# A change to a kernel

A Trainium2 kernel in raw Bass. Each change is traced through the code before it is run; then its result is given, and at the end why.

## The inputs

From the reference program:

~~~python
D_MODEL = 1024
BATCH = 1
SEQ = 2048
DEPTH = 1
DEC_BATCH = 8
DEC_SEQ = 1
PAST_LEN = 4096
PAGE_SIZE = 128
N_META = 16
D_MIX = D_MODEL
D_ATT = D_MIX // 2
D_RNN = D_MIX - D_ATT
HEAD_DIM = 64
N_ATT_HEADS = D_ATT // HEAD_DIM
N_RNN_BLOCKS = 8
RNN_BLOCK = D_RNN // N_RNN_BLOCKS
RNN_CONV = 4
RG_C = 8.0
D_FF = 11 * D_MODEL // 4
FFN_CONV = 3
Q_BLOCK = 128
EPS = 1e-6
ATT_SCALE = HEAD_DIM ** -0.5
FORGET_BIAS_LO = 2.0
FORGET_BIAS_HI = 6.0
D_IN = 3 * D_ATT + N_ATT_HEADS + 2 * D_RNN
SPLIT_IDX = (D_ATT, 2 * D_ATT, 3 * D_ATT, 3 * D_ATT + N_ATT_HEADS, 3 * D_ATT + N_ATT_HEADS + D_RNN)
kernel_name = 'fox_rglru_hymba_decode_step'
~~~

The reference program's inputs, by name, type and shape:

~~~text
x_prompt: float32 [1, 2048, 1024]
x_sample: float32 [8, 1, 1024]
cache_k: float32 [1, 320, 128, 8, 64]
cache_v: float32 [1, 320, 128, 8, 64]
cache_logf: float32 [1, 320, 128, 8]
state_rnn_h: float32 [1, 8, 512]
state_rnn_conv: float32 [1, 8, 3, 512]
state_ffn_conv: float32 [1, 8, 2, 2816]
page_table: int32 [8, 32]
meta_tokens: float32 [16, 1024]
norm_mix: float32 [1, 1024]
w_in: float32 [1, 1024, 2568]
b_forget: float32 [1, 8]
rnn_conv_w: float32 [1, 4, 512]
rnn_conv_b: float32 [1, 512]
w_rg_a: float32 [1, 8, 64, 64]
b_rg_a: float32 [1, 512]
w_rg_x: float32 [1, 8, 64, 64]
b_rg_x: float32 [1, 512]
rg_lambda: float32 [1, 512]
norm_att_out: float32 [1, 512]
norm_rnn_out: float32 [1, 512]
w_out: float32 [1, 1024, 1024]
norm_ffn: float32 [1, 1024]
w_ffn_up: float32 [1, 1024, 5632]
ffn_conv_w: float32 [1, 3, 2816]
ffn_conv_b: float32 [1, 2816]
w_ffn_down: float32 [1, 2816, 1024]
norm_final: float32 [1024]
~~~

## The kernel

This version passes the check below. Parts that the changes do not touch are left out, as marked.

~~~python
from contextlib import ExitStack
import numpy as np
import concourse.bass as bass
from concourse import mybir
F32 = mybir.dt.float32
F32R = mybir.dt.float32r
BF16 = mybir.dt.bfloat16
I32 = mybir.dt.int32
ALU = mybir.AluOpType
ACT = mybir.ActivationFunctionType
AX = mybir.AxisListType
P = 128
# ... lines 13 to 16 left out
NH = 8
# ... lines 18 to 31 left out
NS = 8
# ... lines 33 to 42 left out
NPG = NS * PAGES
# ... lines 44 to 51 left out
def inner_landed(f):
    return 16 * (f // NGR) + 16 + (32 * 4 * NS + 16 if f % NGR >= 3 else 0)
# ... lines 54 to 62 left out
        self.at, self.per, self.base = self.base + self.k, per, self.base + self.k + i * per
# ... lines 64 to 161 left out
def build(nc, a, out):
    ctx = ExitStack()
    with ctx:
# ... lines 165 to 177 left out
        mixT = dram("mixT", (DM, TP))
        x2T = dram("x2T", (DM, TP))
        gT = dram("gT", (DFF, TP))
        qrow = dram("qrow", (NS, DATT))
# ... lines 182 to 188 left out
        prior = sb("prior", [P, P], F32)
# ... lines 190 to 192 left out
        rstate = sb("rstate", [P, 4, 3, NS], F32)
# ... lines 194 to 240 left out
        cb = sb("cb", [P, NS, 1 + PAGES, NH], F32, m2)
        od = sb("od", [P, DATT], F32, m2)
        cnew = sb("cnew", [P, NS, NH], F32, m2)
# ... lines 244 to 281 left out
        fstate = sb("fstate", [P, FC, 2, NS], F32, m3)
# ... lines 283 to 316 left out
        over = sb("over", [P, 6 * KC * P + 4 * P + FC * 4 + FC * 2 * NS + TP + TP + 2 + TP + 2 + 4 * BW + 2 * P - 6 * BW - 2 * FH * P
# ... lines 318 to 367 left out
        phase_end = sem("phase_end")
# ... lines 369 to 377 left out
        va_ld = [sem("va_ld0"), sem("va_ld1")]
# ... lines 379 to 382 left out
        nt = sem("nt")
        na = sem("na")
        sT = sem("sT")
        ex = sem("ex")
        pv = sem("pv")
        dec = x_pad
        rd = sem("rd")
        rd_ld = sem("rd_ld")
        on = sem("on")
        ao_st = [sem("ao_st0"), sem("ao_st1")]
# ... lines 393 to 396 left out
        kpp = sem("kpp")
        kd = sem("kd")
        kf = sem("kf")
        mr = sem("mr")
        de = sem("de")
        dn = sem("dn")
        vd = sem("vd")
        df = sem("df")
        od_s = sem("od_s")
        av = sem("av")
        at_s = sem("at_s")
# ... lines 408 to 420 left out
        mix_at = [32 * 4 * NS + 16] * 8 + [24 * NH + 16, 24 * NH + 32]
# ... lines 422 to 456 left out
        def _(e):
            for s in (*x_st, *t_st, *z_st, r_st, r_gate, r_act, r_y, t_pe, t_ev, pv, kf, df, vd, mr, *ao_st, od_s,
                      at_s, *tt_st, tt_ev, *go_st, gcv, tt_pe, y_tp, y_tk):
# ... lines 460 to 473 left out
            e.dma_start(xin[NMETA:NMETA + NS, 0], a["x_sample"][:, 0, :]).then_inc(x_last, 16)
# ... lines 475 to 509 left out
            def fetch_keys(s, g):
                e.wait_ge(kpp, 16 * s + g - 3)
                e.sem_inc(go, 1)
                fetch_pages("cache_k", Kpg, kg_ld, s, g)
            def fetch_cached_values(s, g):
                e.wait_ge(vd, 16 * s + g + 1)
                e.sem_inc(go, 1)
                fetch_pages("cache_v", Vpg, vg_ld, s, g)
            def sync_head(i, u, order, more):
                for what, n in order:
                    if what == "k" and n < 8 + 8 * min(more, 1) + 8 * (more > 1) and more:
                        fetch_keys(i + 1 + n // 16, n % 16)
                    if what == "v" and n < (20 if more else 16):
                        fetch_cached_values(i + n // 16, n % 16)
                    if what == "values" and more:
                        e.wait_ge(pv, 51 * i + 1)
                        e.sem_inc(go, 1)
                        fetch_values(i + 1, 1 - u)
                    if what == "head" and more > 1:
                        e.wait_ge(prep, 7 * i + 14)
                        e.sem_inc(go, 1)
                        e.wait_ge(dec, i + 3)
                        e.sem_inc(go, 1)
                        fetch_head(i + 2)
                    if what == "query" and more > 1:
                        e.wait_ge(kf, 4 * i + 5)
                        e.sem_inc(go, 1)
                        fetch_query(i + 2, u)
            for st in z_st:
                e.wait_ge(st, 128 + 32 + 1)
            e.wait_ge(f_st, 80)
            e.wait_ge(g_mm, 5 * (NIN - 1))
            e.dma_start(K0[0:HD], kT[0:HD, :]).then_inc(st_ld, 16)
            e.dma_start(K0[HD:P], kT[0:HD, :]).then_inc(st_ld, 16)
            e.dma_start(pgid[:], a["page_table"]).then_inc(pg_ld, 16)
            e.dma_start(pgcol[:], a["page_column"]).then_inc(pg_ld, 16)
            e.wait_ge(r_sc, 4)
            e.dma_start(Qst[0:HD], qT[0:HD, :]).then_inc(st_ld, 16)
            e.dma_start(Qst[HD:P], qT[0:HD, :]).then_inc(st_ld, 16)
            e.wait_ge(r_y, 5)
            e.dma_start(mixT[DM - P:DM, :], RX[:, 3:3 + TP]).then_inc(r_st, 16)
            e.wait_ge(c_att2, 1)
            e.dma_start(Kst2[HD + 2:HD + 4], decayT[:, 0, :]).then_inc(x_first, 16)
            e.wait_ge(pg_ld, 32)
            def fetch_first_keys(g):
                if g >= 4:
                    e.wait_ge(kpp, g - 3)
                fetch_pages("cache_k", Kpg, kg_ld, 0, g)
            e.wait_ge(g_mm, 5 * NIN)
            for g in range(2):
                fetch_first_keys(g)
            e.wait_ge(t_ev, 49)
            e.wait_ge(t_pe, 53)
            fetch_query(0, 0)
            for g in range(2, 4):
                fetch_first_keys(g)
            e.wait_ge(phase_end, 4)
            e.dma_start(cnew[:].rearrange("p s h -> p (s h)"),
                        out["logf_sample"][0, :, 0].rearrange("s h -> (s h)").partition_broadcast(P)).then_inc(lf_ld, 16)
            e.wait_ge(c_att, 1)
            fetch_values(0, 0)
            e.sem_inc(vd, 3)
            for g in range(4, 8):
                fetch_first_keys(g)
            e.wait_ge(prep, 7)
            e.wait_ge(dec, 2)
            e.wait_ge(c_att2, 4)
            fetch_head(1)
            for g in range(8, PAGES // 2):
                fetch_first_keys(g)
                if g == 8:
                    fetch_query(1, 1)
            e.wait_ge(lf_tp, 16)
            e.wait_ge(c_att, 2)
            for g in range(4):
                fetch_cached_values(0, g)
            for g in range(4):
                fetch_keys(1, g)
            sync_head(0, 0, load_order(True, False), 2)
            for ii in range(2):
                for v in range(2):
                    sync_head(2 * ii + 1 + v, 1 - v, load_order(False, False), 2)
# ... lines 592 to 598 stand in the diff
            def fetch_norm(n):
                src = mixT.rearrange("(k p) n -> p k n", p=P)
                if n == 9:
                    e.dma_start(MF[:, 0:4, 9 * HB:TPR], src[:, 0:4, 9 * HB:TPR]).then_inc(mix_ld[n], 16)
                    e.dma_start(MF[:, 4:8, 9 * HB:TP], src[:, 4:8, 9 * HB:TP]).then_inc(mix_ld[n], 16)
                else:
                    e.dma_start(MF[:, :, cols(n, HB)], src[:, :, cols(n, HB)]).then_inc(mix_ld[n], 16)
            def fetch_x2_rows(n, half):
                b, s = n - 10, n % NRS
                src = x2T.rearrange("(k p) n -> p k n", p=P)
                if half == 0 and n >= 10 + NRS:
                    if (n - NRS) % 2 == 0:
                        e.wait_ge(nst, 10 + (n - NRS - 10) // 2 + 1)
                    else:
                        e.wait_ge(nlo, 10 + (n - NRS - 11) // 2 + 1)
                e.wait_ge(xs_st[b // 2], 16 * (4 * half + 4))
                e.dma_start(NR[:, s, 4 * half:4 * half + 4], src[:, 4 * half:4 * half + 4, cols(b, HB)])\
                    .then_inc(nr_ld[s], 16)
            def fetch_first_residual(k):
                m, j, s = k % 2, k // 2, k % NB
                if k >= NB:
                    e.wait_ge(xs_st[s], 16)
                    e.wait_ge(x2_acc, NT + k - NB + 1)
                e.dma_start(XS[:, s], xT[m * P:(m + 1) * P, cols(j)]).then_inc(xs_ld[s], 16)
            def fetch_residual(m):
                for j in range(NB):
                    e.wait_ge(xs_st[j], 16 * m)
                    e.wait_ge(x2_acc, NT + 5 * (m - 1) + j + 1)
                    e.dma_start(XS[:, j], xT[m * P:(m + 1) * P, cols(j)]).then_inc(xs_ld[j], 16)
            fetch_norm(0)
            fetch_v(0, 0)
            fetch_norm(1)
            fetch_norm(2)
            fetch_v(1, 1)
            for n in range(3, 5):
                fetch_norm(n)
# ... lines 635 to 640 stand in the diff
            e.wait_ge(v_lo, 1)
            fetch_v(2, 0)
            e.wait_ge(v_lo, 2)
            fetch_v(3, 1)
            for k in range(7, 10):
                fetch_first_residual(k)
            e.dma_start(ftab[:], a["ffn_table"]).then_inc(c_ld, 16)
            e.dma_start(fstate[:], a["ffn_state"]).then_inc(c_ld, 16)
            for m in range(2, 8):
                fetch_residual(m)
                e.wait_ge(v_lo, m + 1)
                fetch_v(m + 2, m % 2)
                if m == 5:
                    for n in range(10, 10 + NRS):
                        fetch_x2_rows(n, 0)
            for n in range(10, 20):
                if n >= 10 + NRS:
                    fetch_x2_rows(n, 0)
                fetch_x2_rows(n, 1)
            with e.Fori(1, FC) as f:
                for u in range(2):
                    e.wait_ge(v_lo, 2 * f + 7 + u)
                    e.dma_start(VR[:, u], a["w_up"][f, u]).then_inc(v_ld[u], 16)
            e.wait_ge(v_lo, 52)
            e.wait_ge(u_mm, 5 * 51)
            def fetch_down(n, oc, h):
                if not (isinstance(n, int) and n < 2):
                    e.wait_ge(d_lo, n - 1)
                e.dma_start(DR[:, h], a["w_down"][oc, h]).then_inc(dr_ld[h], 16)
            def fetch_inner(j, q):
                f = FH * j + q
                if j == 0:
                    for st in go_st:
                        e.wait_ge(st, 16 * NB * (q + 1) + 1)
                if f >= NGR:
                    e.wait_ge(gg_lo, f - NGR + 1)
                e.dma_start(GR[f % NGR], gT[2 * q * P:(2 * q + 2) * P, cols(j)].rearrange("(k p) n -> p k n", p=P))\
                    .then_inc(gr_ld[f % NGR], 16)
            def fetch_x2(n, oc, j, v):
                if not (isinstance(n, int) and n < 2):
                    e.wait_ge(y_tp, n)
                e.dma_start(YX[:, v], x2T[bass.ds(oc * P, P), cols(j)]).then_inc(yx_ld[v], 16)
            fetch_inner(0, 0)
            fetch_down(0, 0, 0)
            for q in range(1, 3):
                fetch_inner(0, q)
            e.wait_ge(u_mm, 5 * 52)
            fetch_inner(0, 3)
            fetch_down(1, 0, 1)
            for q in range(4, NGR):
                fetch_inner(0, q)
            for j in range(NB):
                def sync_pair(i, last=False, fills=((), (), (), ())):
                    n, oc = 16 * j + 4 * i, 2 * i
                    ahead = not (last and j == NB - 1)
                    for c in range(4):
                        if c < 2:
                            fetch_down(n + c + 2, oc + 1, c)
                        elif ahead:
                            fetch_down(n + c + 2, 0 if last else oc + 2, c - 2)
                        if c == 1:
                            fetch_x2(8 * j + oc + 1, oc + 1, j, 1)
                        if c == 3 and ahead:
                            fetch_x2(8 * j + oc + 2, 0 if last else oc + 2, j + 1 if last else j, 0)
                        if j < NB - 1:
                            for q in fills[c]:
                                fetch_inner(j + 1, q)
                if j == 0:
                    fetch_down(2, 1, 0)
                    fetch_inner(0, 7)
                    fetch_x2(0, 0, 0, 0)
                    fetch_inner(0, 8)
                    fetch_down(3, 1, 1)
                    for q in range(9, FH):
                        fetch_inner(0, q)
                    fetch_x2(1, 1, 0, 1)
                    e.dma_start(gfin[:], a["norm_final"][0].partition_broadcast(P)).then_inc(nf_ld, 16)
                    fetch_down(4, 2, 0)
                    fetch_down(5, 2, 1)
                    fetch_x2(2, 2, 0, 0)
# ... lines 721 to 727 left out
        def _(e):
# ... lines 729 to 773 left out
            e.sem_inc(phase_end, 1)
# ... lines 775 to 808 left out
            def pool_products(s, v, first, last):
                for g in range(first, last):
# ... lines 811 to 813 left out
                    if done > 3:
                        e.wait_ge(kd, done - 3)
                    if done:
                        e.wait_ge(kpp, done)
                    e.sem_inc(go, 1)
                    e.tensor_tensor(prod[:, g % 4], Kpg[:, g % 4], qb[:, v].unsqueeze(1).to_broadcast([P, 2, DATT]),
                                    ALU.mult).then_inc(kpp, 1)
            pool_products(0, 0, 0, 2)
            e.wait_ge(kpp, 2)
            e.wait_ge(phase_end, 4)
# ... lines 824 to 833 left out
            e.wait_ge(kpp, 4)
# ... lines 835 to 838 left out
            e.wait_ge(kpp, 8)
# ... lines 840 to 842 left out
            e.wait_ge(kpp, 16)
# ... lines 844 to 858 left out
            def pool_head(i, v, more=True):
                e.wait_ge(pv, 51 * i + 1)
                e.wait_ge(kpp, 16 * i + 20)
# ... lines 862 to 864 left out
                e.wait_ge(kpp, 16 * i + 26)
# ... lines 866 to 875 left out
            e.wait_ge(kpp, 16 * NS)
            e.wait_ge(prep, 7 * NH)
            e.sem_inc(phase_end, 1)
            e.wait_ge(phase_end, 8)
# ... lines 880 to 963 left out
        def _(e):
# ... lines 965 to 1001 left out
            e.dma_start(rh0[:, :, 0:NS], a["rnn_h"]).then_inc(c_ld, 16)
# ... lines 1003 to 1011 left out
            def store_pair(c, forget=False):
                for j in range(NB):
# ... lines 1014 to 1017 left out
                    if forget and j == 2:
# ... lines 1019 to 1021 left out
                        e.dma_start(out["logf_sample"][0, :, 0, :], FL[NMETA:NMETA + NS, 16]).then_inc(f_st, 16)
# ... lines 1023 to 1025 left out
                e.dma_start(out["rnn_conv_sample"][0][:, 2, bass.ds(c * P, P)],
                            TS[NMETA:NMETA + NS, 0, 0]).then_inc(t_st[0], 16)
# ... lines 1028 to 1043 left out
            def take_rows(ev, slot, stored, j, kv, c):
# ... lines 1045 to 1055 left out
                if j == NB - 1:
                    e.dma_start(one_k[kv][:, f], TS[NMETA:NMETA + NS, slot, 3]).then_inc(t_st[slot], 16)
            def take_states(ev, slot, stored, c):
# ... lines 1059 to 1064 left out
                e.dma_start(out["rnn_h_sample"][0][:, f], TS[1:1 + NS, slot, 0]).then_inc(t_st[slot], 16)
            for i in range(2):
# ... lines 1067 to 1072 left out
                for u in range(2):
# ... lines 1074 to 1090 left out
                    e.dma_start(qrow[:, bass.ds(c * P, P)], TS[NMETA:NMETA + NS, slot, 0]).then_inc(t_st[slot], 16)
# ... lines 1092 to 1133 left out
            e.sem_inc(phase_end, 1)
            e.wait_ge(phase_end, 4)
            e.sem_inc(ex, 4)
# ... lines 1137 to 1139 left out
                    e.activation(xtp[:, 512 * b:512 * b + 512], PS[:, b, :], ACT.Copy).then_inc(lf_ev, 1)
                for b in range(2):
                    e.wait_ge(lf_tp, 8 * g + b + 3)
                    e.activation(earlier[:, 512 * b:512 * b + 512], PS[:, 4 + b, :], ACT.Copy).then_inc(lf_ev, 1)
                for b in range(2):
                    e.wait_ge(lf_tp, 8 * g + b + 5)
                    e.activation(earlT[:, 512 * b:512 * b + 512], PS[:, 6 + b, :], ACT.Copy).then_inc(lf_ev, 1)
                for b in range(2):
                    e.wait_ge(lf_tp, 8 * g + b + 7)
                    e.activation(cwith[:, 4 * b:4 * b + 4, 4 * g:4 * g + 4],
                                 PS[:, 4 + b, :].rearrange("p (h s g) -> p h s g", h=4, g=PAGES), ACT.Copy).then_inc(lf_ev, 1)
            def sample_exp(s, v):
                e.wait_ge(kf, 4 * s + 5)
                e.sem_inc(go, 1)
                e.activation(sc[:, v], sc[:, v], ACT.Exp).then_inc(de, 1)
            def maxima_row(i, v, g):
                w = min(512, TP - 512 * g)
                e.wait_ge(nt, 5 * i + g + 1)
                e.activation(QA[HD:HD + 2, v, 512 * g:512 * g + w], PS[HD:HD + 2, 3 - g % 2, 0:w], ACT.Copy)\
                    .then_inc(na, 1)
            for g in range(NB):
                maxima_row(0, 0, g)
            def evict(i, u, j):
                w = BW if j < NB - 1 else LASTP
                e.wait_ge(pv, 51 * i + ENDS[j] + 2)
                if j == 0:
                    e.wait_ge(ao_st[u], 8 * (i - u) + 1)
                e.activation(AO[0:HD + 1, u, j * BW:j * BW + w], PS[0:HD + 1, 4 + (u + j) % 2, 0:w], ACT.Copy)\
                    .then_inc(on, 1)
            def row_out(i, u, blocks):
                e.wait_ge(on, 5 * i + blocks + 5)
                w = min(blocks * BW, TPR)
                rows = w // (DEN_W if blocks == NB else 26)
                e.dma_start(RD[0:rows, 0, 0:w // rows], AO[HD:HD + 1, u, 0:w].rearrange("o (p n) -> o p n", p=rows))\
                    .then_inc(rd_ld, 16)
            def turned_out(i, blocks):
                e.wait_ge(rd, 3 * i + 1)
                w = min(blocks * BW, TPR)
                rows = w // (DEN_W if blocks == NB else 26)
                e.dma_start(rdenT[bass.ds(i, 1), 0:w].rearrange("o (p n) -> (o p) n", p=rows), RD[0:rows, 1, 0:w // rows])\
                    .then_inc(rd_ld, 16)
            def spread(i, blocks):
                e.wait_ge(rd_ld, 48 * i + 32)
                w = min(blocks * BW, TPR)
                e.dma_start(rden[0:HD, 0:w], rdenT[bass.ds(i, 1), 0:w].rearrange("o n -> (o n)").partition_broadcast(HD))\
                    .then_inc(rd_ld, 16)
            def store_out(i, u, blocks):
                e.wait_ge(rd, 3 * i + 3)
                w = min(blocks * BW, TPR)
                e.dma_start(mixT[bass.ds(i * HD, HD), 0:w], AO[0:HD, u, 0:w]).then_inc(ao_st[u], 16)
            def store_last():
                e.wait_ge(on, 5 * NH + 5)
                e.dma_start(mixT[(NH - 1) * HD:NH * HD, (NB - 1) * BW:TPR], AO[0:HD, 1, (NB - 1) * BW:TPR])\
                    .then_inc(ao_st[1], 16)
            def act_head(i, u, plan):
                for t, (j, kt, q0, n, kr) in enumerate(TILES):
                    e.wait_ge(sT, 51 * i + t + 1)
                    if t >= 3:
                        e.wait_ge(pv, 51 * i + t - 1)
                    e.activation(PT[0:kr, t % 3, 0:n], PS[0:kr, (u + t) % 2, 0:n], ACT.Exp, scale=0.125).then_inc(ex, 1)
                    for what, n in plan[t - 1] if t else ():
                        if what == "row":
                            maxima_row(i + 1, 1 - u, n)
                        if what == "exps":
                            sample_exp(i + n, (u + n) % 2)
                        h, v, blocks = (i, u, NB - 1) if n else (i - 1, 1 - u, NB)
                        if what == "evict":
                            evict(i, u, n)
                        if what == "evict last":
                            evict(i - 1, 1 - u, NB - 1)
                        if what == "row out":
                            row_out(h, v, blocks)
                        if what == "turned":
                            turned_out(h, blocks)
                        if what == "spread":
                            spread(h, blocks)
                        if what == "store":
                            store_out(h, v, blocks)
            act_head(0, 0, PLANS[0])
            for ii in range(3):
# ... lines 1220 to 1233 stand in the diff
                    e.wait_ge(na_s, 1)
                e.activation(SQ[:, :, cols(n, HB)], MF[:, :, cols(n, HB)], ACT.Square).then_inc(nsq, 1)
            def norm_root(n):
                e.wait_ge(nmm, n + 1)
                if n >= 2:
                    e.wait_ge(nsp, nsp0 + n - 1)
                e.activation(NG[:, n % 2], PS[:, 5, 0:QW], ACT.Sqrt, bias=epsT[:], scale=2 / DM).then_inc(nrs, 1)
            def norm_high(n):
                c = cols(n, HB)
                e.wait_ge(nst, n + 1)
                e.activation(MH[:, :, c], MF[:, :, c], ACT.Copy).then_inc(nhi, 1)
            def x2_root(j):
                e.wait_ge(nmm, 10 + j + 1)
                e.activation(R2[:, cols(j)], PS[:, 5 + j % 2, 0:BW], ACT.Sqrt, bias=epsT[:], scale=1 / DM)\
                    .then_inc(nrs, 1)
            def x2_high(n):
                e.wait_ge(nr_ld[n % NRS], rows_landed(n))
                e.wait_ge(u_mm, 35 + (n - 10) // 2 + 1)
                e.activation(MH[:, :, cols(n - 10, HB)], NR[:, n % NRS], ACT.Copy).then_inc(nhi, 1)
            def store_first_sum(k):
                m, j, s = k % 2, k // 2, k % NB
                e.wait_ge(u_ev, k + 6)
                e.dma_start(x2T[m * P:(m + 1) * P, cols(j)], XS[:, s]).then_inc(xs_st[s], 16)
# ... lines 1257 to 1264 stand in the diff
                    norm_square(n + 1)
                if n:
                    norm_high(n - 1)
                if n >= 7:
                    store_first_sum(n - 7)
            norm_high(9)
            for k in range(3, 10):
                store_first_sum(k)
            for m in range(2, 7):
                for j in range(NB):
                    store_sum(m, j)
            store_sum(7, 0)
            for j in range(1, NB):
                store_sum(7, j)
                x2_high(8 + 2 * j)
                x2_high(9 + 2 * j)
                x2_root(j - 1)
            x2_high(18)
            x2_high(19)
            x2_root(NB - 1)
            def act_up(i, u):
                f = 2 * i + u
                def store_inner(j):
                    e.wait_ge(u_ev, 5 * (9 + 2 * f) + j + 6)
                    e.dma_start(gT[bass.ds(f * P, P), cols(j)], GO[:, (u + j) % 2]).then_inc(go_st[(u + j) % 2], 16)
                for j in range(NB):
                    e.wait_ge(gcv, 5 * f + j + 2)
                    s = (u + j) % 2
                    e.activation(GC[:, s], GC[:, s], ACT.Gelu_apprx_tanh).then_inc(gge, 1)
                    if j == 1:
                        e.wait_ge(tt_pe, f + 2)
                        e.wait_ge(tt_st[u], 32 * i + 1)
                        e.activation(TT[:, u], PS[0:TAIL, 7, 0:P], ACT.Copy).then_inc(tt_ev, 1)
                        e.wait_ge(tt_ev, f + 2)
                        e.dma_start(out["ffn_conv_prompt"][0, 0][:, bass.ds(f * P, P)], TT[NMETA - 2:NMETA, u])\
                            .then_inc(tt_st[u], 16)
                        e.dma_start(out["ffn_conv_sample"][0][:, 1, bass.ds(f * P, P)], TT[NMETA:NMETA + NS, u])\
                            .then_inc(tt_st[u], 16)
                    if j:
                        store_inner(j - 1)
                store_inner(NB - 1)
            e.dma_start(out["ffn_conv_sample"][0][:, 0, :], a["state_ffn_conv"][0][:, 1, :]).then_inc(f_st, 16)
            with e.Fori(0, FC // 2) as i:
                for u in range(2):
                    act_up(i, u)
            e.wait_ge(u_mm, 5 * 52)
            rows_of = [(m * P, w) for m, w in ((0, P), (1, P), (2, P), (3, TAIL))]
            def split_down(n, h):
                e.wait_ge(dr_ld[h], 8 * (n - h) + 16)
                if not (isinstance(n, int) and n < 2):
                    e.wait_ge(dk, FH * (n - 1))
                e.activation(DH[h][:], DR[:, h], ACT.Copy).then_inc(d_hi, 1)
            def inner_high(j, q):
                f = FH * j + q
                e.wait_ge(gr_ld[f % NGR], inner_landed(f))
                if f >= RING:
                    e.wait_ge(dk, 176 * (j - 1) + (FH * 14 + 2 * (q - 5) + 2 if q >= 5 else 0))
                e.activation(GH[:, f % RING], GR[f % NGR], ACT.Copy).then_inc(gg_hi, 1)
            def take_sum(n, oc, v):
                e.wait_ge(y_tp, n + 2)
                e.sem_inc(go, 1)
                src = PS[:, 4 + v, :].rearrange("p (m n) -> p m n", n=P)
                e.activation(YT[:, 0:3, bass.ds(oc * P, P)], src[:, 0:3], ACT.Copy)
                e.activation(YT[0:TAIL, 3, bass.ds(oc * P, P)], src[0:TAIL, 3], ACT.Copy)
                one = bass.ds(oc, 1)
                e.wait_ge(y_tk, n + 1)
                e.sem_inc(go, 1)
                for m in range(3):
                    e.activation(ysq[:, m], src[:, m], ACT.Square, accum_out=yq[:, m, one])
                e.activation(ysq[0:TAIL, 3], src[0:TAIL, 3], ACT.Square, accum_out=yq[0:TAIL, 3, one]).then_inc(y_tk, 1)
            def final_root(j):
                e.wait_ge(y_rc, 3 * j + 1)
                e.activation(yr[:, 0:3], yr[:, 0:3], ACT.Sqrt, bias=epsT[:], scale=1.0 / DM)
                e.activation(yr[0:TAIL, 3:4], yr[0:TAIL, 3:4], ACT.Sqrt, bias=epsT[0:TAIL], scale=1.0 / DM)\
                    .then_inc(y_sq, 1)
            def final_store(j):
                yp = out["y_prompt"][0]
                for m, (o, w) in enumerate(rows_of):
                    e.wait_ge(y_nm, 4 * j + m + 2)
                    t = j * BW + o - NMETA
# ... lines 1345 to 1347 left out
                    if hi < w:
                        e.dma_start(out["y_sample"][:, 0, :], YT[hi:hi + NS, m]).then_inc(y_st, 16)
# ... lines 1350 to 1390 left out
        def _(e):
# ... lines 1392 to 1515 left out
            for i in range(2):
                for u in range(2):
# ... lines 1518 to 1524 left out
                    smp = slice(TPR, TPR + NS)
                    for j in range(NB):
# ... lines 1527 to 1541 left out
                        else:
# ... lines 1543 to 1550 left out
                            e.scalar_tensor_tensor(out=r[:, smp], in0=x[:, 3 + TPR:3 + TPR + NS], scalar=tap(3),
# ... lines 1552 to 1592 left out
            e.sem_inc(phase_end, 1)
# ... lines 1594 to 1611 left out
            def page_scores(s, v, g):
                e.wait_ge(kpp, 16 * s + g + 1)
                e.tensor_reduce(sc[:, v, 1 + 2 * g:3 + 2 * g, :], prod[:, g % 4].rearrange("p b (h d) -> p b h d", d=HD), AX.X,
                                ALU.add).then_inc(kd, 1)
# ... lines 1616 to 1622 left out
            for p in range(len(PIECES)):
                piece_max(0, p, (2, 3))
                if p == CACHED[0]:
                    e.wait_ge(phase_end, 4)
# ... lines 1627 to 1632 left out
            e.sem_inc(on, 5)
            new_bias(1)
            e.memset(VA[:, 1, :, HD:HD + 1], 1.0).then_inc(c_att, 1)
            def scores_end(s, v):
                e.wait_ge(kd, 16 * s + 16)
# ... lines 1638 to 1659 left out
            def sample_sums(s, v):
                e.wait_ge(de, s + 1)
# ... lines 1662 to 1665 left out
            def dve_head(i, u, plan):
                def invert(i, rows, w):
                    e.wait_ge(rd_ld, 48 * i + 16)
                    e.reciprocal(RD[0:rows, 1, 0:w], RD[0:rows, 0, 0:w]).then_inc(rd, 1)
                def times(i, u, w, half):
                    e.wait_ge(rd_ld, 48 * i + 48)
                    part = slice(half * (w // 2), w if half else w // 2)
                    e.tensor_tensor(AO[0:HD, u, part], AO[0:HD, u, part], rden[0:HD, part], ALU.mult).then_inc(rd, 1)
                def decay_rows(h, v):
                    e.wait_ge(pv, 51 * h - 50)
# ... lines 1676 to 1708 left out
            def sample_divide(s):
                if isinstance(s, int) and s == 0:
                    e.wait_ge(c_att2, 15)
                e.wait_ge(vd, 16 * s + 20)
# ... lines 1713 to 1716 left out
            def sample_keep(s):
                e.wait_ge(av, s + 1)
                e.tensor_copy(attS[:, :, bass.ds(s, 1)], PS[:, 7, 0:4].unsqueeze(2)).then_inc(at_s, 1)
# ... lines 1720 to 1725 left out
            e.wait_ge(pv, 51 * NH + 1)
            e.reciprocal(AO[HD:HD + 1, 0, 0:LASTP], PS[HD:HD + 1, 4 + NB % 2, 0:LASTP]).then_inc(rd, 1)
            e.wait_ge(ao_st[1], 16 * 4 + 1)
            e.tensor_copy(AO[0:HD, 1, at], PS[0:HD, 4 + NB % 2, 0:LASTP]).then_inc(rd, 1)
            e.wait_ge(rd, 3 * NH + 2)
            e.wait_ge(pv, 51 * NH + 2)
            e.tensor_tensor(AO[0:HD, 1, at], AO[0:HD, 1, at], PS[0:HD, 6, 0:LASTP], ALU.mult).then_inc(on, 1)
            e.wait_ge(at_s, NS + 1)
            e.wait_ge(on, 5 * NH + 5)
            e.wait_ge(kf, 4 * NS + 1)
            e.wait_ge(dn, 2 * NS)
            e.wait_ge(nm, 2 * NH)
            e.sem_inc(phase_end, 1)
            e.wait_ge(phase_end, 8)
# ... lines 1740 to 1800 left out
            with e.Fori(0, FC // 2) as i:
                g_steps.start(i, 2 * (2 * NB + 3 + NB))
                for u in range(2):
# ... lines 1804 to 1809 left out
                    def convolve(j):
# ... lines 1811 to 1823 left out
                        if j == NB - 1:
                            g_steps.inc(ins)
                            d = d[:, LASTP:LASTP + NS]
# ... lines 1827 to 1832 left out
                            ins = e.scalar_tensor_tensor(out=d, in0=x[:, 2 + TPR:2 + TPR + NS], scalar=tap(2), in1=d,
# ... lines 1834 to 1903 left out
        def _(e):
# ... lines 1905 to 2021 left out
            e.sem_inc(phase_end, 1)
            def max_piece(i, v, p, banks):
# ... lines 2024 to 2030 left out
                elif not (isinstance(i, int) and i == 0):
                    e.wait_ge(na, 5 * i)
# ... lines 2033 to 2039 left out
            def maxima_rows(i, g):
                if g == 0:
                    e.wait_ge(nm, 2 * i + 2)
                if g >= 2:
                    e.wait_ge(na, 5 * i + g - 1)
# ... lines 2045 to 2049 left out
                mm.then_inc(nt, 1)
# ... lines 2051 to 2079 left out
            for p in range(len(PIECES)):
                max_piece(0, 0, p, (2, 3))
                if p == CACHED[0]:
                    e.wait_ge(phase_end, 4)
# ... lines 2084 to 2100 left out
            def pe_head(i, u, plan):
                def scores(t):
                    j, kt, q0, n, kr = TILES[t]
                    if t == 0:
                        e.wait_ge(na, 5 * i + 5)
                        e.wait_ge(prep, 7 * i + 7)
                    e.wait_ge(ex, 51 * i + t + 3)
                    o = PS[0:kr, (u + t) % 2]
                    ks, qs = slice(kt * P, kt * P + kr), slice(q0, q0 + n)
                    e.matmul(o[:, 0:n], KA[0:HD + 4, u, ks], QA[0:HD + 4, u, qs], start=True, stop=False)
                    d = min(n, kt * P + P - q0)
                    mm = e.matmul(o[:, 0:n], KB[:, u, ks], QB[:, u, qs], start=False, stop=d <= 0)
                    if d > 0:
                        m = q0 - kt * P
                        mm = e.matmul(o[:, 0:d], identB[0:kr, 0:kr], maskK[0:kr, m:m + d], start=False, stop=True)
                    mm.then_inc(sT, 1)
                def values(t):
                    j, kt, q0, n, kr = TILES[t]
                    if kt == 0:
                        e.wait_ge(on, 5 * i + j + 4)
                        if j == 0:
                            e.wait_ge(va_ld[u], 24 * (i - u) + 48)
                    e.wait_ge(ex, 51 * i + t + 5)
                    o = q0 - j * BW
                    e.matmul(PS[0:HD + 1, 4 + (u + j) % 2, o:o + n], VA[0:kr, u, kt], PT[0:kr, t % 3, 0:n], start=(kt == 0),
                             stop=t in ENDS).then_inc(pv, 1)
                def weight_sum():
                    e.wait_ge(dn, 2 * i + 2)
                    e.wait_ge(at_s, i + 1)
                    e.sem_inc(go, 1)
                    e.matmul(PS[:, 7, 0:1], dwide[:, u], onesF[:, 0:1], start=True, stop=True).then_inc(df, 1)
                def pages(g):
                    if g == 0:
                        e.wait_ge(od_s, 2 * i + 2)
                        if isinstance(i, int) and i == 0:
                            e.wait_ge(c_att2, 7)
                    for b in (2 * g, 2 * g + 1):
                        e.wait_ge(vg_ld[b % 4], 32 * (4 * i + b // 4) + 32)
                    ends = g == PAGES // 4 - 1
                    if ends:
                        e.wait_ge(va_ld[u], 24 * (i - u) + 48)
                        e.sem_inc(go, 1)
                        e.matmul(PS[0:NH, 7, :], scw[0:1, u, 0, :], vnew[:, u], start=False, stop=False)
                    for c in range(4):
                        page = 4 * g + c
                        mm = e.matmul(PS[32 * c:32 * c + 32, 7, :],
                                      scw[:, u, 1 + page:5 + page, :].rearrange("p a h -> p (a h)"),
                                      Vpg[:, (page // 2) % 4, page % 2], start=(g == 0), stop=ends)
                        if c % 2:
                            mm.then_inc(vd, 1)
                scores(0)
                for t in range(len(TILES)):
                    if t + 1 < len(TILES):
                        scores(t + 1)
                    values(t)
                    for what, n in plan[t]:
                        if what == "columns":
                            sample_columns(i - 1 + n)
                        if what == "piece":
                            if n == 2 and plan is not PLANS[0]:
                                e.wait_ge(kf, 4 * i + 5)
                            max_piece(i + 1, 1 - u, n, (2, 3, 6))
                        if what == "turn":
                            turn_max(i + n, (u + n) % 2, 6 + (plan is PLANS[0] and n == 0))
                        if what == "spread max":
                            spread_max(i + n, 6 + (plan is PLANS[0] and n == 0))
                        if what == "row":
                            maxima_rows(i + 1, n)
                        if what == "weight sum":
                            weight_sum()
                        if what == "pages":
                            pages(n)
            def sample_columns(s):
                e.wait_ge(od_s, 2 * s + 3)
                for c in range(4):
                    mm = e.matmul(PS[:, 7, c:c + 1], od[:, c * P:(c + 1) * P], onesF[:, 0:1], start=True, stop=True)
                mm.then_inc(av, 1)
            pe_head(0, 0, PLANS[0])
            for ii in range(3):
                for v in range(2):
                    pe_head(2 * ii + 1 + v, 1 - v, PLANS[1])
            pe_head(7, 1, PLANS[2])
            e.wait_ge(rd, 3 * NH + 1)
            e.matmul(PS[0:HD, 6, 0:LASTP], onesF[HD:HD + 1, 0:HD], AO[HD:HD + 1, 0, 0:LASTP], start=True, stop=True)\
                .then_inc(pv, 1)
            e.wait_ge(pv, 51 * NH + 2)
# ... lines 2187 to 2193 stand in the diff
                    e.wait_ge(nrs, n)
                for q in range(KC // 2):
                    for g in range(4):
                        o = n * HB + (g % 2) * QW
                        mm = e.matmul(PS[32 * g:32 * g + 32, 5, 0:QW], onesF[:, 0:32],
                                      SQ[:, KC // 2 * (g // 2) + q, o:o + QW], start=(q == 0), stop=(q == KC // 2 - 1))
                mm.then_inc(nmm, 1)
            def norm_spread(n):
                e.wait_ge(nrc, n + 1)
                if n >= 2:
                    e.wait_ge(nst, n - 1)
                for g in range(4):
                    mm = e.matmul(PS[:, 6 + n % 2, QW * g:QW * g + QW], pick[:, g], NG[:, n % 2], start=True, stop=True)
                mm.then_inc(nsp, 1)
            def x2_total(j):
                e.wait_ge(x2_acc, NT + 35 + j + 1)
                e.wait_ge(nrs, max(10 + j - 1, 10))
                e.matmul(PS[:, 5 + j % 2, 0:BW], onesF[:], R2[:, cols(j)], start=True, stop=True).then_inc(nmm, 1)
            def first_dense(k):
                u, j, s = k % 2, k // 2, k % NB
                e.wait_ge(u_ev, k + 1)
                for c in range(KC):
                    for q, (w, x) in enumerate(((VH, MH), (VH, ML), (VL, MH))):
                        mm = e.matmul(PS[:, s, 0:full(j)], w[:, u, c], x[:, c, j * BW:j * BW + full(j)], start=(c == 0 and q == 0),
                                      stop=(c == KC - 1 and q == 2))
                mm.then_inc(u_mm, 1)
            def dense(m, u, j):
                e.wait_ge(u_ev, 5 * m + j + 1)
                for k in range(KC):
                    for q, (w, x) in enumerate(((VH, MH), (VH, ML), (VL, MH))):
                        mm = e.matmul(PS[:, j, 0:full(j)], w[:, u, k], x[:, k, j * BW:j * BW + full(j)], start=(k == 0 and q == 0),
                                      stop=(k == KC - 1 and q == 2))
                mm.then_inc(u_mm, 1)
            norm_total(0)
            e.wait_ge(c_pool, 21)
            for n in range(3):
                norm_total(n + 1)
                norm_spread(n)
            e.wait_ge(v_lo, 2)
            for j in range(NB):
                e.wait_ge(nlo, 2 * j + 2)
                e.wait_ge(nlo_dve, nlo0 + 2 * j + 2)
                for k in (2 * j, 2 * j + 1):
                    first_dense(k)
                    if k + 4 < 10:
                        norm_total(k + 4)
                    if k + 3 < 10:
                        norm_spread(k + 3)
            with e.Fori(1, 3) as i:
                for u in range(2):
                    e.wait_ge(v_lo, 2 * i + u + 1)
                    for j in range(NB):
                        dense(2 * i + u, u, j)
            for m in (6, 7):
                e.wait_ge(v_lo, m + 1)
                for j in range(NB):
                    dense(m, m % 2, j)
                    if m == 7 and j >= 2:
                        x2_total(j - 2)
            e.wait_ge(v_lo, 9)
            for j in range(NB):
                e.wait_ge(nst, 10 + j + 1)
                e.wait_ge(nlo, 10 + j + 1)
                dense(8, 0, j)
                if j < 2:
                    x2_total(j + 3)
            def values_chunk(f, u):
                e.wait_ge(v_lo, 2 * f + 10)
                for j in range(NB):
                    dense(9 + 2 * f, 1, j)
                    if j == 0:
                        e.wait_ge(u_ev, 5 * (8 + 2 * f) + 10)
                        e.wait_ge(tt_ev, f + 1)
                        e.sem_inc(go, 1)
                        e.transpose(PS[0:TAIL, 7, 0:P], GP[u][:, 2 + TP - TAIL:2 + TP], identF[:]).then_inc(tt_pe, 1)
            values_chunk(0, 0)
            with e.Fori(0, 10) as i:
                for u in range(2):
                    f = 2 * i + u + 1
                    e.wait_ge(v_lo, 2 * f + 9)
# ... lines 2274 to 2314 left out
_OUTS = [
    ("y_prompt", (1, SEQ, DM)), ("y_sample", (NS, 1, DM)),
    ("k_prompt", (1, 1, TPR, NH, HD)), ("v_prompt", (1, 1, TPR, NH, HD)), ("logf_prompt", (1, 1, TPR, NH)),
    ("rnn_h_prompt", (1, 1, DRNN)), ("rnn_conv_prompt", (1, 1, 3, DRNN)), ("ffn_conv_prompt", (1, 1, 2, DFF)),
    ("k_sample", (1, NS, 1, NH, HD)), ("v_sample", (1, NS, 1, NH, HD)), ("logf_sample", (1, NS, 1, NH)),
    ("rnn_h_sample", (1, NS, DRNN)), ("rnn_conv_sample", (1, NS, 3, DRNN)), ("ffn_conv_sample", (1, NS, 2, DFF)),
# ... lines 2321 to 2324 left out
def lay_out(x):
# ... lines 2326 to 2330 left out
    order = [chunked(forget)[0]] + [c[12 + i // 2 + 4 * (i % 2)] for i in range(8)]
# ... lines 2332 to 2345 left out
    o["rnn_state"] = x["state_rnn_conv"][0].reshape(NS, 3, 4, P).transpose(3, 2, 1, 0)
    o["rnn_h"] = x["state_rnn_h"][0].reshape(NS, 4, P).transpose(2, 1, 0)
    rows = [x["ffn_conv_w"][0][j] for j in range(3)] + [x["ffn_conv_b"][0]]
    o["ffn_table"] = np.stack(rows).reshape(4, FC, P).transpose(2, 1, 0)
    o["ffn_state"] = x["state_ffn_conv"][0].reshape(NS, 2, FC, P).transpose(3, 2, 1, 0)
# ... lines 2351 to 2370 left out
~~~

## The check

Each version is built for the chip and then run in the instruction-level simulator with its race detector on. The run must end, and the outputs must be finite and agree with the reference within bounds. A version can fail by a data race, a semaphore race, a deadlock, NaN or inf, wrong values, a read of memory that it has not written, or a refusal by the build. The simulator fills memory that was never written with NaN and refuses most reads of bytes that still belong to an earlier tile. The race detector takes semaphore waits and drains, with what follows from them, as order. Queue order serves between TensorE's matmuls and transposes, except in the row-tile case below; on another engine it does not order a compute instruction's write after an earlier compute instruction's read, whatever the distance. It also counts as data races, when nothing orders them, two engines on one PSUM bank and 32-partition quadrant, reads included; two matmuls from different row tiles of one tiling mode into one bank and quadrant; and two Pool instructions in which different Q7 cores both read or both write the same 16 partitions, the cores being counted from each operand's start partition. A wait on an engine's compute instruction covers its earlier compute instructions. Most reads of SBUF or PSUM bytes last written under another tensor's name are refused, padding included.

## Change 1, to the kernel above

~~~diff
--- before.py
+++ after.py
@@ -592,7 +592,16 @@
             sync_head(5, 1, load_order(False, False), 2)
             sync_head(6, 0, load_order(False, False), 1)
             sync_head(7, 1, load_order(False, True), 0)
-            e.wait_ge(phase_end, 8)
+            e.wait_ge(pv, 51 * NH + 1)
+            e.wait_ge(vd, 16 * NS + 4)
+            e.wait_ge(kd, 16 * NS)
+            e.wait_ge(kpp, 16 * NS)
+            e.wait_ge(nt, 5 * NH)
+            e.wait_ge(rd_ld, 48 * NH)
+            e.wait_ge(rd, 3 * NH)
+            e.wait_ge(ao_st[0], 16 * 4 + 1)
+            e.wait_ge(ao_st[1], 16 * 4 + 1)
+            e.wait_ge(av, NS)
             def fetch_v(m, u):
                 src = a["w_out"][m] if m < 8 else a["w_up"][(m - 8) // 2, m % 2]
                 e.dma_start(VR[:, u], src).then_inc(v_ld[u], 16)
@@ -635,6 +644,8 @@
             for k in range(NB):
                 fetch_first_residual(k)
             for n in range(5, 10):
+                if n == 8:
+                    e.wait_ge(ao_st[1], 16 * 5 + 1)
                 fetch_norm(n)
             for k in range(5, 7):
                 fetch_first_residual(k)
@@ -1220,14 +1231,6 @@
                 for v in range(2):
                     act_head(2 * ii + 1 + v, 1 - v, PLANS[1])
             act_head(7, 1, PLANS[2])
-            store_last()
-            e.wait_ge(ao_st[0], 16 * 4 + 1)
-            e.wait_ge(ao_st[1], 16 * 5 + 1)
-            e.wait_ge(na, 5 * NH)
-            e.wait_ge(ex, 51 * NH + 4)
-            e.wait_ge(de, NS)
-            e.sem_inc(phase_end, 1)
-            e.wait_ge(phase_end, 8)
             def norm_square(n):
                 e.wait_ge(mix_ld[n], mix_at[n])
                 if n == 9:
@@ -1257,8 +1260,17 @@
             def store_sum(m, j):
                 e.wait_ge(u_ev, 5 * m + j + 6)
                 e.dma_start(x2T[m * P:(m + 1) * P, cols(j)], XS[:, j]).then_inc(xs_st[j], 16)
+            store_last()
+            e.wait_ge(pv, 51 * NH + 1)
+            norm_square(0)
+            e.wait_ge(ao_st[0], 16 * 4 + 1)
+            e.wait_ge(ao_st[1], 16 * 5 + 1)
+            e.wait_ge(na, 5 * NH)
+            e.wait_ge(ex, 51 * NH + 4)
+            e.wait_ge(de, NS)
+            e.sem_inc(phase_end, 1)
+            e.wait_ge(phase_end, 8)
             e.activation(warm[:], epsT[:], ACT.Sqrt)
-            norm_square(0)
             for n in range(10):
                 norm_root(n)
                 if n < 9:
@@ -2187,7 +2199,8 @@
             e.wait_ge(df, NS + 1)
             e.wait_ge(av, NS)
             e.sem_inc(phase_end, 1)
-            e.wait_ge(phase_end, 8)
+            e.wait_ge(on, 5 * NH + 5)
+            e.wait_ge(at_s, NS + 1)
             def norm_total(n):
                 e.wait_ge(nsq, n + 1)
                 if n:
~~~

### Trace

1. The hunks, in order.
 - Sync queue, before `fetch_v`: `phase_end >= 8` becomes ten waits on pv, vd, kd, kpp, nt, rd_ld, rd, both ao_st and av. The fills behind them are MF, reading mixT, VR and XS.
 - Sync queue, norm loop: `ao_st[1] >= 81` is added before `fetch_norm(8)`.
 - ScalarE: `store_last()`, the five waits, the increment and `phase_end >= 8` leave their place.
 - ScalarE: they return below the helpers, with `pv >= 409` and `norm_square(0)` between `store_last()` and the waits. `warm` stays after the barrier.
 - TensorE: its `phase_end >= 8` becomes `on >= 45` and `at_s >= 9`. Banks 5, 6 and 7 and SQ are concerned.

2. Are the sync thresholds reachable without a later phase? `pv` reaches `51 * 8 + 1 = 409` with an initial 1 and the last `values`; the extra matmul makes 410. `vd` is preset by `e.sem_inc(vd, 3)` and the prior 1, and each head adds two increments for each of eight page groups, 16 in all: 4 + 128 = 132, the new threshold. `kd` and `kpp` reach 128. `nt` reaches 5 * 8 = 40. `rd_ld` gains 16 for each of row out, turned and spread, so 384. `rd` gains three per head, so 24. `av` reaches 8. Every number is one that the old heads produce.

3. Is there a cycle through ScalarE? It now waits in `norm_square(0)` for `mix_ld[0] >= 32*4*8+16 = 1040`, before adding to phase_end. That DMA is `fetch_norm(0)`, behind the ten waits only. None of these counts needs phase_end 8: `store_out(7)` and the last `spread` are in `act_head(7, ...)`, DVE's products and TensorE's columns are in their own heads. `fetch_norm(8)` waits for 81, which `store_last()` supplies, and that was issued before `norm_square(0)`. `store_last` needs `on >= 45`, from DVE's last multiply, which needs TensorE's `pv` 410; neither depends on sync fills. No cycle.

4. Can `ao_st[1] >= 65` be met by a mixture of two stores? The Trainium skill's DMA page warns that two DMAs in flight on one semaphore can fill a count together. The stores of heads 1, 3, 5 and 7 make 1 + 64 = 65, and `store_last` makes 81. DVE executes `e.wait_ge(ao_st[1], 16 * 4 + 1)` before its copy into AO, before the multiply that gives `on` 45. `store_last` waits for that 45. Head 7's store has therefore landed before `store_last` is issued, and 65 has a single meaning. `ao_st[0]` has four stores and reaches 65 with nothing after them.

5. Does mixT hold what `fetch_norm(n)` reads? Heads 0 to 6 store whole widths. Head 7 stores `w = min(4 * BW, TPR)` columns in `store_out`, and the rest in `store_last`, from `(NB - 1) * BW`. With HB half of BW, n = 0 to 7 covers columns below 4*BW, satisfied by 65. n = 8 starts at 4*BW and has the added wait for 81. n = 9 comes later on the same queue. The recurrent rows were stored in the first phase; the line that waits for r_st is left out, but sync still passes `phase_end >= 4` far above. The sample columns of the attention rows are not fetched, since n = 9 reads rows 0:4 only to TPR.

6. Do the shared load semaphores race? The bases 1024 and 192 show that mix_ld reuses the page and value load semaphores. TensorE's last page wait is `32 * (4*7 + 3) + 32 = 1024`; `vd >= 132` comes after those matmuls. Pool's key products are finished at `kpp >= 128`. The value waits end at `24 * 6 + 48 = 192` for both slots, before the last pv and vd. New increments follow the old consumers.

7. Which attention buffers might a fill overwrite while still used? The facts obtained from the ten waits are these. `pv` 409 follows every `values`, which waits for its exponential; `scores(0)` of head 7 waits for `na >= 40` and `prep >= 56`. So PT, KA, QA, KB, QB and VA are finished. `nt` 40 follows `nm >= 16`. `av` 8 follows `od_s >= 17`, hence DVE's division for sample 7 and DVE's earlier instructions; that division waits for vd 132. `weight_sum` waits for `dn >= 16`, and `kf` 33 precedes `sample_exp(7)`, whose result feeds the page matmuls. `kd` 128 ends the reads of prod. `rd` 24 and `rd_ld` 384 end rden and RD use by the heads.

8. What is left running? DVE's final reciprocal writes `AO[HD:HD+1, 0, ...]`, TensorE reads it, DVE's copy and multiply write `AO[0:HD, 1, at]`, and `store_last` reads that. DVE may also still run `sample_keep(7)` into attS. Would MF, VR or XS lie over AO or attS? The placements, including the `over` expression, are left out or cut off. attS feeds the sample columns later, so it must survive into the third phase. AO is the open case: sync waits for 65 on ao_st[1] before n = 0 and for 81 only before n = 8. The printed lines show no overlap.

9. Is SQ safe for `norm_square(0)`? It writes `SQ[:, :, cols(0, HB)]` after `mix_ld[0]`, so it inherits all ten waits plus ScalarE's own 409. The same residue as in step 8 applies: only the AO tail and attS are live. Its input `MF[:, :, cols(0, HB)]` has landed when the semaphore is at 1040. ScalarE writes SBUF and touches no bank here. `warm` moving behind it only changes which activation comes first.

10. TensorE: is bank 5 free for `norm_total(0)`? It waits for `nsq >= 1`, issued after every ScalarE evict. DVE's reads of bank 5, `PS[HD:HD + 1, 4 + NB % 2, ...]` and the tensor_copy, come before `on` 45: 5 preset, 5*7 + 4 from ScalarE, and one from DVE. The on wait therefore covers them, and also the read of bank 6. Bank 7's last reader is `sample_keep(7)`, covered by `at_s >= 9` (1 preset and 8).

11. Later TensorE work: `norm_total(1)` needs `nsq >= 2`, which ScalarE issues after phase_end 8, so everything from there on is again behind all four engines. `norm_spread` needs nrc as well. Banks 0 to 3 are first rewritten in `first_dense`, later still. `onesF` is read by both phases and `norm_total(0)` only reads it; no printed line rewrites it in between.

12. Sync's later fills: `fetch_v(2, 0)` waits for `v_lo`, and `fetch_first_residual(5)` for xs_st and x2_acc. Only ten MF pieces, two VR slots and five XS slots can be early. ftab and fstate follow `v_lo >= 2`. The producers of v_lo stand after their own barrier as far as is printed.

13. Weighing: no deadlock, the counts are unambiguous, PSUM handover is closed, and mixT is covered by the split 65/81 waits. The riskiest access is the early fill of MF, VR and XS (and the SQ write) beside the AO tail. The head buffers are closed by `e.wait_ge(pv, 51 * NH + 1)` with `e.wait_ge(av, NS)`; AO rests on an unprinted placement. If there is a fault it would be a data race there. The forecast is that the version passes.

Verdict before the run: it passes the check (chance of passing: 74 in 100).

### Result

The version passed the check. It also gave the right result on a Trainium2 chip.

## Why change 1 passed

A near version failed with a data race:

~~~text
RaceCondition: Single-core race (core 0)
READ(mixT) without proper synchronization with prior op WRITE(mixT) that updates ao_st1 to 81, but this READ only waited on ao_st1 >= 65. Both are SDMA packets (numbered per (queue, engine) ring, over the whole run, in the order their producers registered them): prior is packets on HWDGE queue of Activation (qActDynamicHW) engines 0,1,2,3,4,5,6,7,8,9,10,11,12,13,14,15 (#275 on engine 0); current is packets on HWDGE queue of SP (qSPDynamicHW) engines 0,1,2,3,4,5,6,7,8,9,10,11,12,13,14,15 (#651 on engine 0): different DMA queues, and nothing but a waited semaphore orders packets across queues. R [cut]
[cut]
~~~

From that version to this one:

~~~diff
--- before.py
+++ after.py
@@ -645,4 +645,6 @@
                 fetch_first_residual(k)
             for n in range(5, 10):
+                if n == 8:
+                    e.wait_ge(ao_st[1], 16 * 5 + 1)
                 fetch_norm(n)
             for k in range(5, 7):
@@ -1230,12 +1232,4 @@
                     act_head(2 * ii + 1 + v, 1 - v, PLANS[1])
             act_head(7, 1, PLANS[2])
-            store_last()
-            e.wait_ge(ao_st[0], 16 * 4 + 1)
-            e.wait_ge(ao_st[1], 16 * 5 + 1)
-            e.wait_ge(na, 5 * NH)
-            e.wait_ge(ex, 51 * NH + 4)
-            e.wait_ge(de, NS)
-            e.sem_inc(phase_end, 1)
-            e.wait_ge(phase_end, 8)
             def norm_square(n):
                 e.wait_ge(mix_ld[n], mix_at[n])
@@ -1267,6 +1261,15 @@
                 e.wait_ge(u_ev, 5 * m + j + 6)
                 e.dma_start(x2T[m * P:(m + 1) * P, cols(j)], XS[:, j]).then_inc(xs_st[j], 16)
+            store_last()
+            e.wait_ge(pv, 51 * NH + 1)
+            norm_square(0)
+            e.wait_ge(ao_st[0], 16 * 4 + 1)
+            e.wait_ge(ao_st[1], 16 * 5 + 1)
+            e.wait_ge(na, 5 * NH)
+            e.wait_ge(ex, 51 * NH + 4)
+            e.wait_ge(de, NS)
+            e.sem_inc(phase_end, 1)
+            e.wait_ge(phase_end, 8)
             e.activation(warm[:], epsT[:], ACT.Sqrt)
-            norm_square(0)
             for n in range(10):
                 norm_root(n)
@@ -2197,5 +2200,6 @@
             e.wait_ge(av, NS)
             e.sem_inc(phase_end, 1)
-            e.wait_ge(phase_end, 8)
+            e.wait_ge(on, 5 * NH + 5)
+            e.wait_ge(at_s, NS + 1)
             def norm_total(n):
                 e.wait_ge(nsq, n + 1)
~~~

The change replaces one barrier by counts, so each early access needs a waited count that covers it. The easiest to lose was the read of mixT. `store_last()` writes mixT rows `(NH - 1) * HD:NH * HD`, columns `(NB - 1) * BW:TPR`, and takes `ao_st[1]` from 65 to 81. Sync passes only `e.wait_ge(ao_st[1], 16 * 4 + 1)` before its first norm fetches, which covers head 7's store of columns below `4 * BW`. The pieces from n = 8 read the last block. The added `if n == 8: e.wait_ge(ao_st[1], 16 * 5 + 1)` orders them, and n = 9 follows on the same queue.

The near version lacked those two lines. It also lacked the ScalarE and TensorE hunks, which put no wait before this read. Its message points to the missing wait: READ(mixT) "only waited on ao_st1 >= 65" against the write "that updates ao_st1 to 81", on different DMA queues. The rule, that only a waited semaphore orders these packets, is in the message and in the Trainium skill's DMA page.

The other handovers are counted too. ScalarE issues `store_last()` before `norm_square(0)`, so the sync wait for 81 does not depend on phase 8. TensorE's `on >= 45` follows DVE's final reads of banks 5 and 6, and `at_s >= 9` follows `sample_keep(7)`'s read of bank 7.

The trace in hindsight. Step 5 decided it, with step 4 giving 65 one meaning and step 10 closing the banks. Step 2's "`av` reaches 8" holds: the plan that places `sample_columns(i - 1 + n)` is left out, but TensorE's printed `e.wait_ge(av, NS)` before its last `phase_end` increment shows that the count is reached without phase 8. Step 6 says "TensorE's last page wait is `32 * (4*7 + 3) + 32 = 1024`"; it recounts to 1024. Step 8's doubt, AO and attS against MF, VR, XS and SQ, rested on left-out placements; the pass settles that the simulator saw no race there. Steps 5 (`r_st`, HB half of BW) and 12 (producers of `v_lo`) also rested on left-out lines.

To carry over. When a phase barrier is replaced by semaphore counts, match each early DMA read of a DRAM tensor, column block by column block, with the store that writes it and the count that store reaches.
